# A change to a kernel

A Trainium2 kernel in Tile. Each change is traced through the code before it is run; then its result is given, and at the end why.

## The inputs

From the reference program:

~~~python
D_MODEL = 1024
BATCH = 1
SEQ = 1024
DEPTH = 1
D_SSM = 512
SSM_GROUP = 16
N_SSM_GROUPS = D_SSM // SSM_GROUP
SSM_STATE = 64
D_ATTN = D_MODEL - D_SSM
HEAD_DIM = 64
N_Q_HEADS = D_ATTN // HEAD_DIM
N_KV_HEADS = 2
Q_PER_KV = N_Q_HEADS // N_KV_HEADS
KV_DIM = N_KV_HEADS * HEAD_DIM
D_IN = D_SSM + D_ATTN + 2 * KV_DIM
WINDOW = 128
BLOCK = 128
N_BUCKETS = 32
MAX_DISTANCE = 128
D_FF = 2816
CONV_WIDTH = 3
N_MOD = 6
EPS = 1e-6
NEG_INF = -1e30
GRID_W = 64
CTX_LEN = 256
HG_DK = 128
HG_WIDTH = D_MODEL // 2
HG_HEADS = HG_WIDTH // HG_DK
HG_CHUNK = 64
SC_WIDTH = D_MODEL // 4
SC_TAPS = 3
SG_WIDTH = D_MODEL // 4
SG_HEADS = 4
SG_HEAD_DIM = SG_WIDTH // SG_HEADS
SG_CHUNK = 128
MIX_WIDTH = HG_WIDTH + SC_WIDTH + SG_WIDTH
HG_STATE_COLS = 3 * HG_WIDTH
IN_COLS = 5 * HG_WIDTH + 3 * SC_WIDTH + 2 * SG_WIDTH
ALPHA = (2 * DEPTH) ** 0.25
BETA = (8 * DEPTH) ** -0.25
TINY = 1e-30
O_Q = 3 * HG_WIDTH
O_G = 4 * HG_WIDTH
O_SC = 5 * HG_WIDTH
O_SG = O_SC + 3 * SC_WIDTH
def setup_inputs(seed=0):
    out = dict(first_inputs(seed))
    for name, value in second_inputs(seed + 1).items():
        if name != "x":
            out[name + "_2"] = value
    return out
def setup_inputs(seed=0):
    import zlib
    import numpy as np
    out = dict(_drawn_inputs(seed))
    spreads = {}
    factors = {'norm1_w': 3.841,
     'lam_re': 64.0,
     'lam_im': 29.76,
     'log_dt': 35.008,
     'ssm_b_re': 41.672,
     'ssm_b_im': 42.84,
     'ssm_c_re': 43.432,
     'ssm_c_im': 40.272,
     'b_glu': 8.0,
     'q_norm_w': 8.0,
     'k_norm_w': 8.0,
     'sinks': 173.711,
     'out_norm_ssm': 4.94,
     'out_norm_attn': 5.012,
     'norm2_w': 3.887,
     'conv_b': 8.0,
     'ctx_2': 85.911,
     'c_ctx_2': 5.48,
     'hg_norm_g_2': 2.819,
     'sg_ln_g_2': 2.716}
    for name, (base, spread) in spreads.items():
        noise = np.random.default_rng([zlib.crc32(name.encode()), seed]).standard_normal(out[name].shape)
        drawn = base * np.exp(spread * noise) if base else spread * noise
        out[name] = jnp.asarray(drawn.astype(out[name].dtype))
    for name, factor in factors.items():
        out[name] = (out[name] * factor).astype(out[name].dtype)
    return out
~~~

## The kernel

This version passes the check below. Parts that the changes do not touch are left out, as marked.

~~~python
import math
from contextlib import ExitStack
from itertools import cycle
import numpy as np
import concourse.bass as bass
import concourse.tile as tile
from concourse import mybir
F32 = mybir.dt.float32
F32R = mybir.dt.float32r
I32 = mybir.dt.int32
U8 = mybir.dt.uint8
AF = mybir.ActivationFunctionType
ALU = mybir.AluOpType
AX = mybir.AxisListType
P = 128
D = 1024
L = 1024
KT = D // P
NT = L // P
DFF = 2816
NF = DFF // P
PLAIN = 3
EPS = 1e-6
ALPHA = 2.0 ** 0.25
LEVELS = (64, 32, 16, 8, 4, 2, 1)
NEG = -1e30
LN_TINY = math.log(1e-30)
# ... lines 28 to 32 left out
MAGIC = 12582912.0
PI_LO = 3.1415925
COLS = [
# ... lines 36 to 42 left out
COL_AT = {}
# ... lines 44 to 47 left out
NCOL = _o
ROWS = ["bm2", "bm5", "ab2", "ab5", "ln1_g", "ln1_b", "ln2_g", "ln2_b", "sg", "sinks"]
class Net:
    def __init__(self, tc, es, ins, out):
        self.tc, self.nc, self.es, self.a, self.out = tc, tc.nc, es, ins, out
        pool = lambda name, **kw: es.enter_context(tc.tile_pool(name=name, bufs=1, **kw))
        self.cst = pool("cst")
        self.sm = pool("sm")
        self.act = pool("act")
        self.dr = pool("dr", space=bass.MemoryType.DRAM)
        self.w = pool("w")
        self.rawp = pool("raw", side="right")
        self.turn = False
        self.psctx, self.psn = {}, {}
    def col(self, name, i=0, n=1):
        o, _ = COL_AT[name]
        return self.cols[:, o + i:o + i + n]
    def pool(self, es, name, side=None):
        kw = {} if side is None else {"side": side}
        return es.enter_context(self.tc.tile_pool(name=name, bufs=1, **kw))
    def psum(self, layer=0, **roles):
        for k in sorted(self.psctx, reverse=True):
            if k >= layer:
                self.psctx.pop(k).close()
        self.psctx[layer] = es = self.es.enter_context(ExitStack())
        for r, n in roles.items():
            self.psn[r] = cycle([es.enter_context(self.tc.tile_pool(name=f"ps_{r}{j}", bufs=1, space=bass.MemoryType.PSUM))
                                 for j in range(n)])
    def pt(self, role, *shape):
        if callable(role):
            return role(*shape)
        n = 1024 if role.isupper() else 512
        return next(self.psn[role]).tile(list(shape) or [P, n], F32, tag=role, name="ps_" + role, bufs=1)
    def small(self, role, n=1, bufs=3):
        return self.sm.tile([P, n], F32, tag=role, name=role, bufs=bufs)
    def rstd(self, ss, scale):
        nc = self.nc
        nc.vector.tensor_scalar(ss, ss, scale, EPS, op0=ALU.mult, op1=ALU.add)
        nc.gpsimd.tensor_tensor(ss, ss, self.mhalf[:, 0:ss.shape[1]], op=ALU.pow)
    def raw(self, src, third=None):
        if third is None:
            t = self.rawp.tile([P, 1024], F32, tag="wr", name="wr", bufs=2)
        else:
            t = third.tile([P, 1024], F32, tag="wr3", name="wr", bufs=1)
        self.nc.sync.dma_start(t, src)
        return t
    def piece(self, src, row=None, ext=None):
        nc = self.nc
        pool, n, x = (self.w, 4, "") if ext is None else (*ext, "x")
        raw = self.raw(src)
        hi = pool.tile([P, 1024], F32R, tag="wh" + x, name="wh", bufs=n)
        lo = pool.tile([P, 1024], F32R, tag="wl" + x, name="wl", bufs=n)
        if row is not None:
            nc.vector.tensor_tensor(row[0](raw), row[0](raw), row[1], op=ALU.mult)
        self.split(hi, lo, raw)
        return hi, lo
    def split(self, hi, lo, x):
        self.nc.scalar.copy(hi, x)
        self.turn = not self.turn
        (self.nc.gpsimd if self.turn else self.nc.vector).tensor_sub(lo, x, hi.bitcast(F32))
    def split_on(self, eng, hi, lo, x):
        self.nc.scalar.copy(hi, x)
        return eng.tensor_sub(lo, x, hi.bitcast(F32))
    def gate_row(self, i):
        t = self.rawp.tile([P, D], F32, tag="grow", name="grow", bufs=1)
        self.nc.sync.dma_start(t, self.gates[i].partition_broadcast(P))
        return t
    def mm3(self, out, terms):
        n = 3 * len(terms)
        i = 0
        for lh, ll, rh, rl in terms:
            for a, b in ((lh, rh), (lh, rl), (ll, rh)):
                self.nc.tensor.matmul(out, a, b, start=i == 0, stop=i == n - 1)
                i += 1
    def new_act(self):
        return tuple(self.act.tile([P, KT, 512], F32R, tag="a16", name="a16", bufs=4) for _ in range(2))
    def gemm_T(self, out, w, src, kts=KT):
        self.mm3(out, [(w[0][:, k * P:(k + 1) * P], w[1][:, k * P:(k + 1) * P], src[0][:, k], src[1][:, k])
                       for k in range(kts)])
    def gemm_tok(self, out, ws, n, src, j, order=None):
        kk = 1024 // n
        w = lambda k, i: ws[k // kk][i][:, (k % kk) * n:(k % kk) * n + n]
        sl = slice(j * P, (j + 1) * P)
        self.mm3(out, [(src[0][:, k, sl], src[1][:, k, sl], w(k, 0), w(k, 1))
                       for k in order or range(len(ws) * kk)])
    def setup(self):
        nc, a = self.nc, self.a
        self.cols = self.cst.tile([P, NCOL], F32, name="cols")
        nc.sync.dma_start(self.cols, a["cols"])
        self.ident = self.cst.tile([P, P], F32, name="ident")
        nc.sync.dma_start(self.ident, a["ident"])
        self.ones = self.cst.tile([P, P], F32, name="ones")
        nc.vector.memset(self.ones, 1.0)
        self.mhalf = self.cst.tile([P, 32], F32, name="mhalf")
        nc.vector.memset(self.mhalf, -0.5)
        self.half = self.cst.tile([P, 1], F32, name="half")
        nc.vector.memset(self.half, 0.5)
        self.cact = self.cst.tile([P, 24], F32, name="cact")
# ... lines 146 to 149 left out
        self.gates = self.dr.tile([4, D], F32, name="gates")
        self.mods = {}
    def mod_col(self, name, half, acc, bias, role, plus_one=False, gain=None):
# ... lines 153 to 158 left out
        if name not in self.mods:
            self.mods[name] = self.cst.tile([P, KT], F32, name=f"mod_{name}")
        t = self.mods[name][:, 4 * half:4 * half + 4]
        nc.vector.tensor_add(t, ps, self.col(bias, 4 * half, 4))
        if plus_one:
            nc.vector.tensor_scalar(t, t, 1.0, None, op0=ALU.add)
        if gain is not None:
            nc.vector.tensor_mul(t, t, self.col(gain, 4 * half, 4))
    def mod_row(self, i, half, acc, bias, role):
        nc = self.nc
        r = ROWS.index(bias)
        sl = slice(half * 512, half * 512 + 512)
        b = self.sm.tile([1, 512], F32, tag="mrow", name="mrow", bufs=1)
        nc.sync.dma_start(b, self.a["rows"][r:r + 1, sl])
        ps = self.pt(role, 1, 512)
        nc.tensor.matmul(ps, self.ones[:, 0:1], acc, start=True, stop=True)
        nc.vector.tensor_add(b, b, ps)
        nc.sync.dma_start(self.gates[i:i + 1, sl], b)
    def mod_gate1(self, pool):
        nc = self.nc
        accs = [pool.tile([P, 512], F32, tag="pp", name="macc", bufs=2) for _ in range(2)]
        for k in range(KT):
            t = pool.tile([P, D], F32, tag="sb", name="mw", bufs=3)
            nc.sync.dma_start(t, self.a["w_mod"][k * P:(k + 1) * P, 2 * D:3 * D])
            s = self.cact[:, k:k + 1]
            for half, acc in enumerate(accs):
                th = t[:, half * 512:half * 512 + 512]
                if half:
                    nc.scalar.mul(th if k else acc, th, s)
                    if k:
                        nc.gpsimd.tensor_add(acc, acc, th)
                elif k == 0:
                    nc.vector.tensor_scalar(acc, th, s, None, op0=ALU.mult)
                else:
                    nc.vector.scalar_tensor_tensor(acc, th, s, acc, op0=ALU.mult, op1=ALU.add)
        return accs
    MODS_OUT = [("w_mod", 3, [0], "sh2", "bm3"), ("w_mod", 4, [0], "sc2", "bm4")]
    MODS_UP = [("w_mod", 5, 0, 1, "bm5"), ("ada_w", 0, 1, "sh_a", "ab0"), ("ada_w", 0, 2, "sh_a", "ab0"),
               ("ada_w", 1, 1, "sc_a", "ab1"), ("ada_w", 1, 2, "sc_a", "ab1")]
    MODS_DOWN = [("ada_w", 2, 1, 2, "ab2"), ("ada_w", 3, 1, "sh_b", "ab3"), ("ada_w", 4, 1, "sc_b", "ab4")]
    MODS_OUT2 = [("ada_w", 5, [1], 3, "ab5")]
    def mod_put(self, to, half, acc, bias, vec, role):
        if isinstance(to, int):
            self.mod_row(to, half, acc, bias, role)
        else:
            self.mod_col(to + ("c" if vec == 2 else ""), half, acc, bias, role, plus_one=to.startswith("sc"),
                         gain="norm2" if to == "sc2" else None)
    def mods_out(self, pool, plan, role):
        nc, v = self.nc, self.nc.vector
        for w, part, (vec,), to, bias in plan:
            accs = [pool.tile([P, 512], F32, tag="hT", name="macc", bufs=2) for _ in range(2)]
            for k in range(KT):
                t = pool.tile([P, D], F32, tag="xn", name="xn", bufs=4)
# ... lines 212 to 222 left out
    def mod_half(self, w, part, vec, half, acc, pool):
        nc, v = self.nc, self.nc.vector
        def load(k):
            t = pool.tile([P, 512], F32, tag="mw", name="mw", bufs=2)
            nc.sync.dma_start(t, self.a[w][k * P:(k + 1) * P, part * D + half * 512:part * D + half * 512 + 512])
            return t
        t = load(0)
        for k in range(KT):
            yield
# ... lines 232 to 236 left out
            if k < KT - 1:
                t = load(k + 1)
    def mods_up(self, role):
        for w, part, vec, to, bias in self.MODS_UP:
            for half in range(2):
                acc = self.mpool.tile([P, 512], F32, tag="macc", name="macc", bufs=1)
                yield from self.mod_half(w, part, vec, half, acc, self.mpool)
                self.mod_put(to, half, acc, bias, vec, role)
    def mods_down(self, accs, pool):
        self.sums = []
        for w, part, vec, to, bias in self.MODS_DOWN:
            for half in range(2):
                acc = accs[:, len(self.sums)]
                self.sums.append((to, half, acc, bias, vec))
                yield from self.mod_half(w, part, vec, half, acc, pool)
    def mods_end(self, ps):
        for j, (to, half, acc, bias, vec) in enumerate(self.sums):
            self.mod_put(to, half, acc, bias, vec,
                         lambda m, n: ps[0:m, 0:n] if n > 4 else ps[0:m, 4 * j:4 * j + 4])
    def moments(self, x, bn=None):
        nc = self.nc
        first = 0 if bn is None else 1
        if bn is None:
            bn = self.sm.tile([P, 2, 6], F32, tag="bn", name="bn", bufs=4)
        for h in range(first, 2):
            nc.vector.bn_stats(bn[:, h], x[:, h * 512:(h + 1) * 512])
        mv = self.small("mv", 2)
        nc.vector.bn_aggr(mv, bn)
        self.rstd(mv[:, 1:2], 1.0)
        return mv[:, 0:1], mv[:, 1:2]
# ... lines 267 to 281 left out
    def norm_affine(self, x, g, b, bn=None):
        m, r = self.moments(x, bn)
        self.nc.vector.scalar_tensor_tensor(x, x, m, g, op0=ALU.subtract, op1=ALU.mult)
        self.nc.vector.scalar_tensor_tensor(x, x, r, b, op0=ALU.mult, op1=ALU.add)
    def transpose_mod(self, tiles, act, scale, shift, htile, j0=0, role="tp"):
# ... lines 287 to 290 left out
        for i, k0 in enumerate(range(0, KT, kk)):
            if not groups:
                pair = self.pt(role[i % 2] if isinstance(role, tuple) else role), htile()
                groups = [[t[:, c:c + 512].rearrange("p (k n) -> p k n", k=kk) for t in pair]
# ... lines 295 to 309 left out
    def pipe(self, *stages):
        def done(i):
            for j in range(i, i + 1 if i < NT - 1 else NT + len(stages) - 1):
                for k, stage in enumerate(stages):
                    if 0 <= j - k < NT:
                        stage(j - k)
        return done
    def exp_acc(self, pool, out, x, n):
        v = self.nc.vector
        tl = lambda i: pool.tile([P, n], F32, tag=f"e{n}_{i}", name="e", bufs=1)
        y, nf, q, s = tl(0), tl(1), tl(2), tl(3)
        si = pool.tile([P, n], I32, tag=f"ei{n}", name="ei", bufs=1)
# ... lines 322 to 332 left out
    def sincos(self, pool, sn, cs, th, n):
        v = self.nc.vector
        tl = lambda i: pool.tile([P, n], F32, tag=f"sc{n}_{i}", name="sc", bufs=1)
# ... lines 336 to 346 left out
    def cmul(self, eng, outr, outi, ar, ai, br, bi, t0, t1, conj=False):
        eng.tensor_tensor(t0, ar, br, op=ALU.mult)
        eng.tensor_tensor(t1, ai, bi, op=ALU.mult)
        eng.tensor_tensor(outr, t0, t1, op=ALU.add if conj else ALU.subtract)
        eng.tensor_tensor(t0, ai, br, op=ALU.mult)
        eng.tensor_tensor(t1, ar, bi, op=ALU.mult)
        eng.tensor_tensor(outi, t0, t1, op=ALU.subtract if conj else ALU.add)
    def s5_small(self, pool):
        self.s5_buf = lambda r: pool.tile([P, 1152 if r == "C" else 1024], F32, tag="s5" + r, name="s5" + r, bufs=1)
        nc, v = self.nc, self.nc.vector
        s = self.s5 = {}
        tl = lambda n, w=16: s.setdefault(n, pool.tile([P, w], F32, name=f"s5_{n}"))
# ... lines 359 to 361 left out
        s["d"] = pool.tile([16, 32], F32, name="s5_d")
# ... lines 363 to 372 left out
        pw = s["pw"] = pool.tile([P, 2, 9, 16], F32, name="s5_pw")
# ... lines 374 to 377 left out
        t0 = pool.tile([P, 4, 16], F32, name="s5_t0")
        t1 = pool.tile([P, 4, 16], F32, name="s5_t1")
# ... lines 380 to 401 left out
    def s5_tables(self, pool, q):
# ... lines 403 to 406 left out
        raw = pool.tile([P, 4, 4, 16], F32, tag="s5raw", name="s5raw", bufs=1)
# ... lines 408 to 410 left out
        bb = pool.tile([P, 2, 4, 16], F32, tag="s5bb", name="s5bb", bufs=1)
        t0 = pool.tile([P, 4, 16], F32, tag="s5ta", name="s5ta", bufs=1)
        t1 = pool.tile([P, 4, 16], F32, tag="s5tb", name="s5tb", bufs=1)
        self.cmul(v, bb[:, 0], bb[:, 1], bre, bim, bc(s["fr"]), bc(s["fi"]), t0, t1)
        wc = pool.tile([P, 2, 4, 9, 16], F32, tag="s5wc", name="s5wc", bufs=1)
# ... lines 416 to 436 left out
        wint = pool.tile([P, 2, 4, P], F32, tag="s5win", name="s5win", bufs=1)
# ... lines 438 to 452 left out
        dd = pool.tile([16, 8, 16], F32, tag="s5dd", name="s5dd", bufs=1)
# ... lines 454 to 456 left out
        tt = pool.tile([P, 8, P], F32, tag="s5t", name="s5t", bufs=1)
# ... lines 458 to 461 left out
        e = pool.tile([P, 2, 4, P], F32, tag="s5e", name="s5e", bufs=1)
# ... lines 463 to 515 left out
    def block1_in(self):
# ... lines 517 to 524 left out
        xn = []
        def norm_half(h):
            for i in range(4 * h, 4 * h + 4):
                x = m0.tile([P, D], F32, tag="x", name="x", bufs=2)
                nc.sync.dma_start(x, a["x"][i * P:(i + 1) * P])
                t = m0.tile([P, D], F32, tag="xn", name="xn", bufs=8)
                self.norm_tile(x, t, "rms")
                xn.append(t)
        norm_half(0)
        self.s5_small(s5p)
        self.tables = self.s5_tables(s5p, 0)
        for half in range(2):
            ps = self.pt("g", 1, 512)
            acc = m0.tile([P, 512], F32, tag="macc", name="macc", bufs=2)
            w = [self.act.tile([P, KT, 512], F32, tag="a16", name="a16", bufs=4) for _ in range(2)]
# ... lines 540 to 549 left out
            row = m0.tile([1, 512], F32, tag="mrow0", name="mrow0", bufs=1)
# ... lines 551 to 554 left out
        htile = lambda: m0.tile([P, 512], F32, tag="hT", name="hT", bufs=3)
        norm_half(1)
        for h in range(2):
            self.aT.append(self.new_act())
            self.transpose_mod(xn[4 * h:4 * h + 4], self.aT[-1], self.mods["sc1"], self.mods["sh1"], htile)
        es.close()
        self.u_dr = self.dr.tile([4, P, 8, P], F32, name="u_dr")
        self.z_dr = self.dr.tile([4, P, 8, P], F32, name="z_dr")
# ... lines 563 to 572 left out
    def mixers(self):
        nc, v, a = self.nc, self.nc.vector, self.a
        mq = self.mq
        t2 = lambda r: mq.tile([P, 512], F32, tag="q" + r, name="q" + r, bufs=2)
# ... lines 577 to 583 left out
        def attend(s):
            if s < 2 * NT:
                self.attn_score(mq, s, qs, st)
            if 0 < s <= 2 * NT:
                self.attn_values(mq, t2, s - 1, st)
            if s > 2 and s % 2:
                self.attn_out(t2, (s - 3) // 2, st)
        ops = False
        for c in order:
# ... lines 593 to 609 left out
            if c == "Q":
                wq = wq or [self.piece(a["w_q"][k]) for k in range(4)]
                qs.append(self.q_tile(i, wq, old, t2))
            if c == "A":
                if not ops:
                    ops = True
                    self.psum(1, o=1)
                if i % 4 == 0 and len(self.aT) == i // 4:
                    self.aT.append(self.new_act())
                attend(2 * i)
                attend(2 * i + 1)
            if c == "G":
                while len(self.aT) < 2:
                    self.aT.append(self.new_act())
                self.glu(self.pool(gl, "m1g", "right"))
        attend(2 * NT)
# ... lines 626 to 628 left out
    def attn_setup(self, pool):
        self.kT = pool.tile([P, L], F32, name="kT")
        self.v = pool.tile([P, NT, P], F32, name="v")
        self.bias = pool.tile([P, 8, 256], F32, name="bias")
        self.sinks = pool.tile([P, 8], F32, name="sinks")
        r = ROWS.index("sinks")
        self.nc.sync.dma_start(self.sinks, self.a["rows"][r, 0:8].partition_broadcast(P))
        self.kw = pool.tile([P, 1], F32, name="kw")
        self.nc.vector.tensor_mul(self.kw, self.col("qn"), self.col("kn"))
        self.nc.vector.tensor_scalar(self.kw, self.kw, 0.125, None, op0=ALU.mult)
        self.attn_bias(pool)
# ... lines 640 to 654 left out
    def q_tile(self, i, w, act, t2):
# ... lines 656 to 670 left out
        q = self.mq.tile([P, 4, P], F32, tag="q", name="q", bufs=6)
        nc.scalar.copy(q, pt)
        return q
    def attn_bias(self, pool):
        nc, v, a = self.nc, self.nc.vector, self.a
        t2 = lambda t, n: pool.tile([P, 512], F32, tag=t, name="bs", bufs=n)
        wide = pool.tile([P, D], F32, tag="sb", name="bs", bufs=3)
        oh, rb = wide[0:32, 0:384], self.sm.tile([32, 8], F32, tag="rb", name="rb", bufs=1)
# ... lines 679 to 687 left out
        vec = self.dr.tile([8, 384], F32, name="bias_dr")
# ... lines 689 to 698 left out
    def attn_score(self, pool, s, qs, st):
# ... lines 700 to 708 left out
        st[s] = sb = pool.tile([P, 2, 2, 256], F32, tag="sb", name="sb", bufs=3)
# ... lines 710 to 730 left out
    def attn_values(self, pool, t2, s, st):
        nc, v = self.nc, self.nc.vector
        b, j2 = s // 2, s % 2
        nb = min(b + 1, 2)
        sb = st.pop(s)
        if j2 == 0:
            st["po"] = self.pt("o", P, 8, 64)
        po = st["po"]
        for j in range(2):
            pt = self.pt("tp", P, 2, 2, P)
            pts = pool.tile([P, 2, 2, P], F32, tag="pp", name="pp", bufs=2)
            for e in range(2):
                for kk in range(nb):
                    nc.tensor.transpose(pt[:, e, kk], sb[:, e, j, kk * P:(kk + 1) * P], self.ident)
            nc.scalar.copy(pts[:, :, 0:nb], pt[:, :, 0:nb])
            for e in range(2):
                for kk in range(nb):
                    nc.tensor.matmul(po[:, 4 * e + 2 * j2 + j], pts[:, e, kk],
                                     self.v[:, b - nb + 1 + kk, 64 * e:64 * e + 64],
                                     start=kk == 0, stop=kk == nb - 1)
        if j2:
            den = st.pop(("den", b))
            v.reciprocal(den, den)
            st["o", b] = o = t2("n")
            v.tensor_tensor(o.rearrange("p (h d) -> p h d", h=8), po,
                            den[:, :, None].to_broadcast([P, 8, 64]), op=ALU.mult)
    def attn_out(self, t2, b, st):
        nc, v = self.nc, self.nc.vector
        o, sq = st.pop(("o", b)), t2("s")
        ss = self.small("sso")
        nc.scalar.activation(sq, o, AF.Square, accum_out=ss)
        self.rstd(ss, 1.0 / 512)
        v.tensor_scalar(o, o, ss, None, op0=ALU.mult)
        pt = self.pt("tp", P, 4, P)
        for kt in range(4):
            nc.tensor.transpose(pt[:, kt], o[:, kt * P:(kt + 1) * P], self.ident)
        m = t2("s").rearrange("p (k t) -> p k t", k=4)
        v.tensor_tensor(m, pt, self.col("on_attn", 0, 4)[:, :, None].to_broadcast([P, 4, P]), op=ALU.mult)
        hi, lo = (t[:, 4:8, (b % 4) * P:(b % 4 + 1) * P] for t in self.aT[b // 4])
        nc.scalar.copy(hi, m)
        nc.gpsimd.tensor_sub(lo, m, hi.bitcast(F32))
    def glu(self, pool):
        nc, v, a = self.nc, self.nc.vector, self.a
        zp = [tuple(t[:, 0:4] for t in self.aT[n]) for n in range(2)]
        z = []
        for q in range(4):
            z.append(pool.tile([P, 1024], F32, tag="z", name="z", bufs=4))
            nc.sync.dma_start(z[q], self.z_dr[q].rearrange("p t c -> p (t c)"))
            for n in range(2):
                sl = slice(n * 512, n * 512 + 512)
                nc.scalar.copy(zp[n][0][:, q], z[q][:, sl])
                nc.gpsimd.tensor_sub(zp[n][1][:, q], z[q][:, sl], zp[n][0][:, q].bitcast(F32))
        hb = self.small("hb", 4)
        v.tensor_scalar(hb, self.col("b_glu", 0, 4), 0.5, None, op0=ALU.mult)
        w = [self.piece(a["w_glu"][i]) for i in range(2)]
        tot = pool.tile([P, 1024], F32, tag="tot", name="tot", bufs=1)
        for m in range(4):
            wm = [t.rearrange("p (m f) -> p m f", m=2)[:, m % 2] for t in w[m // 2]]
            for n in range(2):
                sl = slice(n * 512, n * 512 + 512)
                ps = self.pt("s5")
                self.gemm_T(ps, wm, zp[n], 4)
                sg = pool.tile([P, 512], F32, tag="sg", name="sg", bufs=2)
                nc.scalar.activation(sg, ps, AF.Tanh, bias=hb[:, m:m + 1], scale=0.5)
                v.scalar_tensor_tensor(z[m][:, sl], sg, 1.0, z[m][:, sl], op0=ALU.add, op1=ALU.mult)
                sq = tot[:, sl] if m == 0 else pool.tile([P, 512], F32, tag="sq", name="sq", bufs=2)
                nc.scalar.activation(sq, z[m][:, sl], AF.Square)
                if m:
                    nc.gpsimd.tensor_add(tot[:, sl], tot[:, sl], sq)
        ssp = self.pt("s5", P, NT)
        for t in range(NT):
            nc.tensor.matmul(ssp[:, t:t + 1], tot[:, t * P:(t + 1) * P], self.ones[:, 0:1], start=True, stop=True)
        ss = self.small("ss8", 8)
        v.tensor_copy(ss, ssp)
        self.rstd(ss, 0.25 / 512)
        v.tensor_scalar(ss, ss, 0.5, None, op0=ALU.mult)
        fs = []
        for n in range(2):
            dg = pool.tile([P, 4, P], F32, tag="sq", name="dg", bufs=2)
            v.tensor_tensor(dg, self.ident[:, None, :].to_broadcast([P, 4, P]),
                            ss[:, 4 * n:4 * n + 4, None].to_broadcast([P, 4, P]), op=ALU.mult)
            fs.append(self.pt("s5", P, 4, P))
            nc.tensor.matmul(fs[n], self.ones, dg, start=True, stop=True)
        for m in range(4):
            for n in range(2):
                zt = z[m].rearrange("p (t c) -> p t c", t=8)[:, 4 * n:4 * n + 4]
                v.scalar_tensor_tensor(zt, zt, self.col("on_ssm", m), fs[n], op0=ALU.mult, op1=ALU.mult)
            for n in range(2):
                zv = z[m].rearrange("p (t c) -> p c t", t=8)[:, 64 * n:64 * n + 64]
                hi, lo = (t[:, m].rearrange("p (c t) -> p c t", t=8) for t in self.aT[n])
                self.split(hi, lo, zv)
    def out_gemm(self, pool, name, gate, xs_in, done, order, alpha=None, step=iter(()), act_in=None):
        nc, v = self.nc, self.nc.vector
        g = self.gate_row(gate)
        def load(nh):
            gh = g[:, None, nh * 512:nh * 512 + 512].to_broadcast([P, 2, 512])
            ws = {}
            for q in dict.fromkeys(k // 2 for k in order):
                ws[q] = self.piece(self.a[name][4 * nh + q], (lambda t: t.rearrange("p (k n) -> p k n", k=2), gh),
                                   (pool, 4) if nh else None)
                if act_in and nh == 0:
                    act_in(2 * q)
                    act_in(2 * q + 1)
            return ws
        ws = [load(0)]
        for nh, i in [(0, 0), (0, 1), (0, 2), (0, 3), (1, 0), (1, 1), (1, 2), (1, 3), *((h, i) for i in range(4, NT) for h in (0, 1))]:
            xo = self.xs[i][:, nh * 512:nh * 512 + 512]
            if nh == 0 and xs_in(i) is not None:
                nc.sync.dma_start(self.xs[i], xs_in(i))
            ps = self.pt("g")
            self.gemm_tok(ps, ws[nh], 512, self.aT[i // 4], i % 4, order)
            if alpha is None:
                v.tensor_add(xo, xo, ps)
            else:
                v.scalar_tensor_tensor(xo, xo, alpha, ps, op0=ALU.mult, op1=ALU.add)
            if nh:
                done(i)
            elif i < 4:
                for _ in range(4):
                    next(step, None)
                if i == 1:
                    ws.append(load(1))
    def block1_out(self):
        nc, a = self.nc, self.a
        self.psum(1, m=1)
        self.m2 = self.es.enter_context(ExitStack())
        self.mpool = self.pool(self.m2, "mods", "right")
        es = ExitStack()
        xs_pool = self.pool(es, "xs", "right")
        self.xs = [xs_pool.tile([P, D], F32, name=f"xs{i}") for i in range(NT)]
        self.x1_dr = self.dr.tile([NT, P, D], F32, name="x1_dr")
        pool = self.pool(es, "ln2")
        turn2 = cycle([(pool, "hT"), (self.mpool, "mw")])
        def htile():
            p, tag = next(turn2)
            return p.tile([P, 512], F32, tag=tag, name=tag, bufs=2)
        new, xn = [], []
        def norm(i):
            nc.sync.dma_start(self.x1_dr[i], self.xs[i])
            xn.append(pool.tile([P, D], F32, tag="xn", name="xn", bufs=4))
            self.norm_tile(self.xs[i], xn[i], "rms")
        def turn(i):
            if i % 4 == 0:
                new.append(self.new_act())
            if i % 2:
                self.transpose_mod(xn[i - 1:i + 1], new[-1], self.mods["sc2"], self.mods["sh2"], htile, i % 4 - 1, ("s5", "tp"))
        self.out_gemm(pool, "w_out", 0, lambda i: a["x"][i * P:(i + 1) * P], self.pipe(norm, turn),
                      (4, 5, 6, 7, 0, 1, 2, 3), step=self.mods_out(pool, self.MODS_OUT, "m"))
        self.aT = new
        es.close()
    def ffn(self, up, down, gate, act_fn, x_dr, setup, done, slots, step=iter(()), alpha=None, mods=False, end_up=lambda: None):
        g_dr = [self.dr.tile([P, L], F32, name=f"g{p}_{up}") for p in range(NF)]
        self.up_proj(up, act_fn, g_dr, step, mods)
        end_up()
        self.down_proj(down, gate, g_dr, x_dr, setup, done, slots, alpha, mods)
    def mm_half(self, out, w, o, bh, bl, start=True, stop=True):
        i = 0
        for k in range(4):
            wh, wl = (t[:, o + k * P:o + (k + 1) * P] for t in w)
            for a, b in ((wh, bh[:, k]), (wh, bl[:, k]), (wl, bh[:, k])):
                self.nc.tensor.matmul(out, a, b, start=start and i == 0, stop=stop and i == 11, skip_group_check=True)
                i += 1
    def behind(self, ins, step):
        with self.tc.issue_after(ins.ins):
            next(step, None)
    def up_proj(self, up, act_fn, g_dr, step, mods):
        nc, v, g = self.nc, self.nc.vector, self.nc.gpsimd
        es = ExitStack()
        tt = self.pool(es, "tt")
        first = self.pool(es, "up0", "right")
        pool = self.pool(es, "up", "right")
        T2, T3, T4 = (tuple(tt.tile([P, 4, 512], F32R, name=f"T{j}{x}") for x in "hl") for j in (2, 3, 4))
        B = [tuple(t[:, 4 * r:4 * r + 4] for t in self.aT[n]) for r in range(2) for n in range(2)]
        B11, B12, B21, B22 = B
        T1, T1f = B12, []
        spare = lambda: (self.mpool if mods else pool).tile([P, 512], F32, tag="macc", name="t1", bufs=1)
        stile = lambda: first.tile([P, 4, 512], F32, tag="S", name="S", bufs=1)
        turn = cycle((None, None, first))
        gtile = lambda: pool.tile([P, L], F32, tag="gt", name="gt", bufs=2)
        def plain(p, order):
            ws = [self.piece(self.a[up][p, part]) for part in range(2)]
            u, gt = self.pt("U"), gtile()
            gs = [self.pt(r) for r in "yv"]
            for n in order:
                self.gemm_T(u[:, n * 512:n * 512 + 512], ws[0], self.aT[n])
                self.gemm_T(gs[n], ws[1], self.aT[n])
                nc.scalar.copy(gt[:, n * 512:n * 512 + 512], gs[n])
            return u, gt
        def sums():
            T1f.extend(pool.tile([P, 512], F32, tag=n, name="t1", bufs=b) for n, b in (("u2", 2), ("u2", 2), ("u4", 1)))
            T1f.append(spare())
            for k in (slice(0, 2), slice(2, 4)):
                f = lambda t, x: t[x][:, k].bitcast(F32)
                t3, t2 = (pool.tile([P, L], F32, tag=n, name="t" + n, bufs=b).rearrange("p (k t) -> p k t", k=2)
                          for n, b in (("cv1", 1), ("cv0", 2)))
                g.tensor_sub(t3, f(B22, 0), f(B12, 0))
                g.tensor_add(t3, t3, f(B22, 1))
                g.tensor_sub(t3, t3, f(B12, 1))
                self.split_on(g, T3[0][:, k], T3[1][:, k], t3)
                for j in range(k.start, k.stop):
                    h, l = ([t[x][:, j].bitcast(F32) for x in range(2)] for t in (B12, B11))
                    v.tensor_sub(T1f[j], h[0], l[0])
                    v.tensor_add(T1f[j], T1f[j], h[1])
                    v.tensor_sub(T1f[j], T1f[j], l[1])
                for b, t in ((B22, T2), (B21, T4)):
                    if b is B22:
                        for j in range(2):
                            v.tensor_sub(t2[:, j], b[0][:, k.start + j].bitcast(F32), T1f[k.start + j])
                    else:
                        v.tensor_sub(t2, f(b, 0), t2)
                    v.tensor_add(t2, t2, f(b, 1))
                    self.split_on(v, t[0][:, k], t[1][:, k], t2)
        def put_t1():
            for k in range(4):
                self.split_on(v, T1[0][:, k], T1[1][:, k], T1f[k])
        def prep(p):
            rv, rg = (self.raw(self.a[up][p, part], next(turn)) for part in range(2))
            A11, A12, A21, A22 = rv[:, 0:512], rv[:, 512:1024], rg[:, 0:512], rg[:, 512:1024]
            S = stile()
            def slot(*xs):
                w = [self.w.tile([P, 1024], F32R, tag=t, name=t, bufs=4) for t in ("wh", "wl")]
                o = 0
                for x in xs:
                    n = x.shape[-1]
                    self.split_on(g, w[0][:, o:o + n], w[1][:, o:o + n], x)
                    o += n
                return w
# ... lines 958 to 966 left out
        def seven(p):
            a, b, c, d = prep(p)
            U, y, z, gt = self.pt("U"), self.pt("y"), self.pt("v"), gtile()
            X, Z = U[:, 0:512], U[:, 512:1024]
            u2 = pool.tile([P, 512], F32, tag="u2", name="u2", bufs=2)
            u4 = pool.tile([P, 512], F32, tag="u4", name="u4", bufs=1)
            self.mm_half(X, a, 0, *B11, stop=False)
            nc.scalar.copy(u2, X)
            self.mm_half(y, a, 512, *T2)
            self.behind(v.tensor_add(u2, u2, y), step)
            self.mm_half(z, b, 0, *T3, stop=False)
            self.behind(v.tensor_add(u4, u2, z), step)
            self.mm_half(Z, b, 512, *T1, stop=False)
            self.behind(v.tensor_add(gt[:, 512:1024], u4, Z), step)
            self.mm_half(X, c, 0, *B21, start=False)
            self.mm_half(z, c, 512, *T4, start=False)
            self.behind(v.tensor_add(gt[:, 0:512], u2, z), step)
            self.mm_half(Z, d, 0, *B22, start=False)
            ins = v.tensor_add(Z, u2, Z)
            if p % 4 == 0:
                self.behind(ins, step)
            return U, gt
        def act(p, us):
            nc.scalar.dma_start(g_dr[p], act_fn(pool, p, us))
# ... lines 991 to 1000 left out
        act(NF - 1, last)
        for _ in step:
            pass
        es.close()
    def down_proj(self, down, gate, g_dr, x_dr, setup, done, slots, alpha, mods):
# ... lines 1006 to 1011 left out
        with self.tc.high_priority(offset=200):
            g = self.gate_row(gate)
        raw = lambda: rpool.tile([P, 1024], F32, tag="rx", name="rx", bufs=3)
        NQ = NF // 2
        step = iter(())
        def load(nh, q):
            gh = g[:, None, nh * 512:nh * 512 + 512].to_broadcast([P, 2, 512])
            r = self.raw(self.a[down][nh * NQ + q])
            w = [self.w.tile([P, 1024], F32R, tag=t, name=t, bufs=4) for t in ("wh", "wl")]
            r2 = r.rearrange("p (k n) -> p k n", k=2)
            self.behind(v.tensor_tensor(r2, r2, gh, op=ALU.mult), step)
            self.split_on(nc.gpsimd, *w, r)
            hs = []
            for p in (2 * q, 2 * q + 1):
                r = raw()
                nc.sync.dma_start(r, g_dr[p])
                h, l = (inner.tile([P, L], F32R, tag=t, name=t, bufs=6) for t in ("gh", "gl"))
                self.behind(self.split_on(v, h, l, r), step)
                hs.append((h, l))
            return w, hs
        def product(ps, i, q, w, hs):
            sl = slice(i * P, (i + 1) * P)
            j = 0
            for x, (h, l) in enumerate(hs):
                wh, wl = (t[:, x * 512:x * 512 + 512] for t in w)
                for a, b in ((h, wh), (h, wl), (l, wh)):
                    nc.tensor.matmul(ps, a[:, sl], b, start=q == 0 and j == 0, stop=q == NQ - 1 and j == 5,
                                     skip_group_check=True)
                    j += 1
        def put(ps, i, nh):
            xo = self.xs[i][:, nh * 512:nh * 512 + 512]
            if alpha is not None:
                v.scalar_tensor_tensor(xo, xo, alpha, ps, op0=ALU.mult, op1=ALU.add)
            else:
                v.tensor_add(xo, xo, ps)
        self.bnx = bn = pool.tile([P, NT, 2, 6], F32, tag="bnx", name="bnx", bufs=1)
        for nh in range(2):
            ps = [self.pt("d") for _ in range(NT)]
            if nh == 0:
                with self.tc.high_priority(offset=200):
                    two = [load(0, q) for q in range(2)]
                for tiles in (slots[:6], slots[6:]):
                    for q in range(2):
                        for i in tiles:
                            product(ps[i], i, q, *two[q])
                lo = self.act.tile([P, KT, 512], F32R, tag="a16", name="a16", bufs=4).bitcast(F32)
                lo = lo.rearrange("p (i k) t -> p i (k t)", i=4)
                hi = pool.tile([P, 4, D], F32, tag="xs", name="xs", bufs=1)
                self.xs = [lo[:, i] for i in range(4)] + [hi[:, i] for i in range(4)]
                if mods:
                    accs = self.act.tile([P, KT, 512], F32R, tag="a16", name="a16", bufs=4).bitcast(F32)
                    step = self.mods_down(accs, pool)
            late = NQ - 3 if nh else NQ
            for q in range(0 if nh else 2, late):
                w, hs = load(nh, q)
                if nh == 0 and q < 6:
                    for i in ((q - 2) * 2, (q - 2) * 2 + 1):
                        nc.sync.dma_start(self.xs[i], x_dr[i])
                for i in slots:
                    product(ps[i], i, q, w, hs)
                    if q == NQ - 1:
                        put(ps[i], i, 0)
                        v.bn_stats(bn[:, i, 0], self.xs[i][:, 0:512])
            if nh:
                for _ in step:
                    pass
                setup(pool, raw, ps)
                three = [load(1, q) for q in range(late, NQ)]
                for i in range(NT):
                    for q in range(late, NQ):
                        product(ps[i], i, q, *three[q - late])
                    put(ps[i], i, 1)
                    if mods and i == 3:
                        self.mods_end(ps[3])
                    done(i)
        es.close()
    def gate1(self, pool, p, us):
        nc, v = self.nc, self.nc.vector
        ts = []
        for part in range(2):
            m = part * NF + p
            wt = lambda j: self.col("conv_w", j * 44 + m)
            t = pool.tile([P, L], F32, tag=f"cv{part}", name="cv", bufs=2 - part)
            nc.scalar.activation(t, us[part], AF.Identity, bias=self.col("conv_b", m), scale=wt(2))
            for j, s in ((1, 1), (0, 2)):
                v.scalar_tensor_tensor(t[:, s:], us[part][:, :L - s], wt(j), t[:, s:], op0=ALU.mult, op1=ALU.add)
            ts.append(t)
        nc.scalar.activation(ts[1], ts[1], AF.Silu)
        v.tensor_mul(ts[0], ts[0], ts[1])
        return ts[0]
    def gate2(self, pool, p, us):
        nc, v = self.nc, self.nc.vector
        wt = lambda j: self.col("fconv_w", j * NF + p)
        t = pool.tile([P, L], F32, tag="cv0", name="cv", bufs=2)
# ... lines 1106 to 1118 left out
    def block1_ffn(self):
        nc = self.nc
        self.x_dr = self.dr.tile([NT, P, D], F32, name="x_dr")
        new, xn, tiles = [], [], {}
        def setup(pool, raw, ps):
            free, tags = cycle(ps[0:3]), cycle(("hT", "mw"))
            own = lambda: pool.tile([P, 1024], F32, tag="xn", name="xn", bufs=1)
            four = cycle((raw, raw, raw, own))
            tiles.update(raw=lambda: next(four)(), ps=lambda: next(free),
                         h=lambda: pool.tile([P, 512], F32, tag=next(tags), name="hT", bufs=2))
        def norm(i):
            nc.sync.dma_start(self.x_dr[i], self.xs[i])
            xn.append(tiles["raw"]())
            self.norm_tile(self.xs[i], xn[i], "ln", act=True, bn=self.bnx[:, i])
        def turn(i):
            if i % 4 == 0:
                new.append(self.new_act())
            if i % 2:
                self.transpose_mod(xn[i - 1:i + 1], new[-1], self.mods["sc_a"], self.mods["sh_a"], tiles["h"],
                                   i % 4 - 1, tiles["ps"])
# ... lines 1139 to 1142 left out
    def block2_in(self):
# ... lines 1144 to 1149 left out
        self.mix_dr = self.dr.tile([KT, P, L], F32, name="mix_dr")
        self.v_dr = self.dr.tile([NT, P, 512], F32, name="v_dr")
        es = ExitStack()
        t3 = self.pool(es, "m3a")
        self.ctxT = tuple(pool.tile([P, KT, 256], F32R, name="ctxT" + s) for s in "hl")
        xn = []
        for i in range(2):
            x = t3.tile([P, D], F32, tag="cx", name="cx", bufs=2)
            nc.sync.dma_start(x, a["ctx"][i * P:(i + 1) * P])
            self.norm_tile(x, x, "ln")
            xn.append(x)
        self.transpose_mod(xn, self.ctxT, self.mods["sc_ac"], self.mods["sh_ac"],
                           lambda: t3.tile([P, 512], F32, tag="hT", name="hT", bufs=2))
        self.vc = pool.tile([P, 2, 512], F32, name="vc")
        wi = [self.piece(a["w2_i"][k]) for k in range(4)]
        for i in range(NT + 2):
# ... lines 1166 to 1171 left out
            if i % 2 == 0:
                t = self.rawp.tile([P, 2, 512], F32, tag="grow", name="vo", bufs=1)
# ... lines 1174 to 1181 left out
    def spatial_gate(self, pool):
        nc, v, a = self.nc, self.nc.vector, self.a
        r = ROWS.index("sg")
        lng = pool.tile([P, 512], F32, tag="lng", name="lng", bufs=1)
        nc.sync.dma_start(lng, a["rows"][r, 0:512].partition_broadcast(P))
        ws = pool.tile([P, 4, P], F32, tag="sgw", name="sgw", bufs=1)
        nc.sync.dma_start(ws, a["sg_w"])
        w = [self.piece(a["w2_sg"][k]) for k in range(4)]
        for half in range(2):
            us = pool.tile([P, 4, 256], F32, tag="us", name="us", bufs=1)
            vs = pool.tile([P, 4, 256], F32, tag="vs", name="vs", bufs=1)
            for j in range(4):
# ... lines 1194 to 1196 left out
                bn = self.sm.tile([P, 4, 6], F32, tag="bn4", name="bn4", bufs=2)
                mv = self.sm.tile([P, 4, 2], F32, tag="mv4", name="mv4", bufs=2)
# ... lines 1199 to 1210 left out
            mo = pool.tile([P, 4, 256], F32, tag="mo", name="mo", bufs=1)
            for g in range(4):
                cs = slice(64 * g, 64 * g + 64)
                ps = self.pt("lv", P, 4, 64)
                nc.tensor.matmul(ps, ws[:, g], vs[:, :, cs], start=True, stop=True)
                v.scalar_tensor_tensor(mo[:, :, cs], ps, self.col("sg_b", g), us[:, :, cs], op0=ALU.add, op1=ALU.mult)
            for kt in range(2):
# ... lines 1218 to 1220 left out
                t = pool.tile([P, 512], F32, tag="sgo", name="sgo", bufs=2)
                nc.scalar.copy(t, ps.rearrange("p j t -> p (j t)"))
                self.mix_out(6 + kt, t, slice(half, half + 1))
    def gemm_Z(self, src):
        w = self.piece(src)
        ps = self.pt("Z")
        for n in range(2):
            self.gemm_T(ps[:, n * 512:n * 512 + 512], w, self.aT[n])
        return w, ps
# ... lines 1230 to 1232 left out
        _, ps = self.gemm_Z(a["w2_sc"][m, 1])
        pr = full("lf")
        nc.scalar.copy(pr, ps)
        _, ps = self.gemm_Z(a["w2_sc"][m, 2])
# ... lines 1237 to 1241 left out
        _, ps = self.gemm_Z(a["w2_sc"][m, 0])
# ... lines 1243 to 1246 left out
    def log_gate(self, z, t, lk):
        nc, v = self.nc, self.nc.vector
        nc.scalar.copy(lk, z)
        v.scalar_tensor_tensor(t, lk, -1.0, lk, op0=ALU.mult, op1=ALU.max)
        nc.scalar.activation(t, t, AF.Tanh, scale=0.5)
        nc.scalar.activation(t, t, AF.Ln, bias=self.half, scale=0.5)
        v.scalar_tensor_tensor(t, lk, 0.0, t, op0=ALU.min, op1=ALU.add)
        v.tensor_sub(lk, t, lk)
        nc.gpsimd.tensor_scalar(t, t, LN_TINY, None, op0=ALU.max)
    def hgrn(self, pool, ctx):
        nc, v, g, a = self.nc, self.nc.vector, self.nc.gpsimd, self.a
        lev = pool.tile([P, len(LEVELS), P], U8, name="lev")
        keep = pool.tile([P, L], U8, name="keep")
        v.memset(keep, 1.0)
        v.memset(keep.rearrange("p (c t) -> p c t", t=P)[:, :, 0:1], 0.0)
        full = lambda n, b=1: pool.tile([P, L], F32, tag=n, name=n, bufs=b)
        half = lambda n, b=1: pool.tile([P, 512], F32, tag=n, name=n, bufs=b)
# ... lines 1264 to 1267 left out
        for h in range(4):
# ... lines 1269 to 1309 left out
            S = [pool.tile([P, 8, P], F32, tag=f"S{r}", name="S", bufs=1) for r in range(2)]
            nc.scalar.copy(S[0][:, 0], st[:, 0])
            nc.scalar.copy(S[1][:, 7], st[:, 1])
            if h == 3:
# ... lines 1314 to 1316 left out
                self.xs = [xs_pool.tile([P, D], F32, name=f"xs{i}") for i in range(5)]
                for i in range(5):
                    nc.sync.dma_start(self.xs[i], self.x_dr[i])
            _, zq = self.gemm_Z(a["w2_h"][h, 2])
            q = full("q")
# ... lines 1322 to 1326 left out
            vh = pool.tile([P, 8, P], F32, tag="vh", name="vh", bufs=1)
            nc.sync.dma_start(vh, self.v_dr[:, :, hs].rearrange("c s v -> s c v"))
            dec = self.sm.tile([P, 2, 8], F32, tag="dec", name="dec", bufs=2)
# ... lines 1330 to 1368 left out
    def gla_scores(self, pool, lev, gla, n):
        nc, v, g = self.nc, self.nc.vector, self.nc.gpsimd
        half = lambda t: pool.tile([P, 512], F32, tag=t, name=t, bufs=2)
# ... lines 1372 to 1399 left out
    def gla_out(self, pool, h, n, gla, pt, tot, vh, S, og):
        nc, v, g = self.nc, self.nc.vector, self.nc.gpsimd
        half = lambda t, k=1: pool.tile([P, 512], F32, tag=t, name=t, bufs=k)
# ... lines 1403 to 1423 left out
        tp = self.pt("tp", P, 4, P)
# ... lines 1425 to 1430 left out
    def mix_out(self, k, t, ns=slice(0, 2)):
        if k in self.mix_late:
            for i, n in enumerate(range(2)[ns]):
                self.split(self.aT[n][0][:, k], self.aT[n][1][:, k], t[:, 512 * i:512 * i + 512])
        else:
            self.nc.sync.dma_start(self.mix_dr[k, :, ns.start * 512:ns.stop * 512], t)
    def row(self, pool, n):
        t = pool.tile([P, D], F32, name=n)
        self.nc.sync.dma_start(t, self.a["rows"][ROWS.index(n)].partition_broadcast(P))
        return t
    def block2_out(self):
        nc, v, a = self.nc, self.nc.vector, self.a
        self.psum(tp=4, g=4)
        es = ExitStack()
        xs_pool = self.pool(es, "xs")
        self.xs += [xs_pool.tile([P, D], F32, name=f"xs{i}") for i in range(5, NT)]
        self.x2_dr = self.dr.tile([NT, P, D], F32, name="x2_dr")
        pool = self.pool(es, "ln4")
        htile = lambda: pool.tile([P, 512], F32, tag="hT", name="hT", bufs=2)
        def mix_in(k):
            if k not in self.mix_late:
                t = self.raw(self.mix_dr[k])
                for n in range(2):
                    self.split(self.aT[n][0][:, k], self.aT[n][1][:, k], t[:, n * 512:n * 512 + 512])
        new, xn, ln = [], [], []
        def norm(i):
            if i == 0:
                ln.extend(self.row(pool, n) for n in ("ln1_g", "ln1_b"))
            self.norm_affine(self.xs[i], *ln)
            nc.sync.dma_start(self.x2_dr[i], self.xs[i])
        def norm2(i):
            xn.append(pool.tile([P, D], F32, tag="xn", name="xn", bufs=4))
            self.norm_tile(self.xs[i], xn[i], "ln", act=True)
        def turn(i):
            if i % 4 == 0:
                new.append(self.new_act())
            if i % 2:
                self.transpose_mod(xn[i - 1:i + 1], new[-1], self.mods["sc_b"], self.mods["sh_b"], htile, i % 4 - 1)
# ... lines 1469 to 1473 left out
    def block2_ffn(self):
        nc = self.nc
        ln = []
        def setup(pool, raw, ps):
            ln.extend(self.row(pool, n) for n in ("ln2_g", "ln2_b"))
        def put(i):
            self.norm_affine(self.xs[i], *ln, bn=self.bnx[:, i])
            nc.sync.dma_start(self.out[0, i * P:(i + 1) * P], self.xs[i])
        self.psum(U=3, y=1, v=1)
        self.ffn("f_up", "f_down", 3, self.gate2, self.x2_dr, setup, put, (2, 3, 4, 5, 6, 7, 0, 1), alpha=ALPHA)
    def run(self):
        self.setup()
        self.block1_in()
        self.mixers()
        self.block1_out()
        self.block1_ffn()
        self.block2_in()
        self.block2_out()
        self.block2_ffn()
def _stat(w):
    k, m = w.shape
    return w.reshape(k // P, P, m // P, P).transpose(2, 1, 0, 3).reshape(m // P, P, k)
def _mov(w, n, kk):
    k, m = w.shape
    t = w.reshape(k // (P * kk), kk, P, m // n, n).transpose(3, 0, 2, 1, 4)
    return t.reshape(-1, P, kk * n)
def _bucket(n):
    n = np.maximum(n, 0)
    log_part = np.log(np.maximum(n, 1) / 16) / math.log(128 / 16)
    large = np.minimum(16 + (log_part * 16).astype(np.int32), 31)
    return np.where(n < 16, n, large).astype(np.int32)
def _arrays(i):
# ... lines 1506 to 1509 left out
    parts = {
# ... lines 1511 to 1515 left out
        "qn": np.tile(i["q_norm_w"][0], 2)[:, None], "kn": np.tile(i["k_norm_w"][0], 2)[:, None],
# ... lines 1517 to 1521 left out
    }
    rows = np.zeros((len(ROWS), D), np.float32)
    rows[0], rows[1], rows[2], rows[3] = b_mod[2], b_mod[5], ada_b[2], ada_b[5]
    for j, n in enumerate(("ln1_g_2", "ln1_b_2", "ln2_g_2", "ln2_b_2")):
        rows[4 + j] = i[n][0]
    rows[8, 0:256], rows[8, 256:512] = i["sg_ln_g_2"][0], i["sg_ln_b_2"][0]
    rows[9, 0:8] = i["sinks"][0]
    pg = lambda t: t.reshape(16, 2, 64, *t.shape[2:]).swapaxes(0, 1).swapaxes(1, 2).reshape(P, 16, *t.shape[2:])
    gp = lambda t: pg(np.reshape(t, (32, 64) + t.shape[3:]))
# ... lines 1531 to 1545 left out
    return {
        "cols": np.concatenate([parts[n] for n, _ in COLS], axis=1), "rows": rows,
        "ident": np.eye(P, dtype=np.float32), "flip": np.eye(P, dtype=np.float32)[::-1],
        "onehot": onehot, "band": band, "levels": np.stack(lev, axis=1).astype(np.float32).reshape(P, -1),
# ... lines 1550 to 1565 left out
def _body(tc, ins, out):
    with ExitStack() as es:
        Net(tc, es, ins, out).run()
_OUTS = [((1, L, D), "float32")]
def kernel(**inputs):
# ... lines 1571 to 1574 left out
    for name, a in _arrays({k: np.asarray(v) for k, v in inputs.items()}).items():
        a = np.ascontiguousarray(a)
        arrays[f"in_{name}"] = a
        args[name] = nc.dram_tensor(f"in_{name}", a.shape, mybir.dt.from_np(a.dtype), kind="ExternalInput").ap()
    shape, dtype = _OUTS[0]
    out = nc.dram_tensor("out_0", shape, mybir.dt.from_np(np.dtype(dtype)), kind="ExternalOutput").ap()
# ... lines 1581 to 1585 left out
~~~

## The check

Each version is built for the chip and then run in the instruction-level simulator with its race detector on. The run must end, and the outputs must be finite and agree with the reference within bounds. A version can fail by a data race, a semaphore race, a deadlock, NaN or inf, wrong values, a read of memory that it has not written, or a refusal by the build. The simulator fills memory that was never written with NaN and refuses most reads of bytes that still belong to an earlier tile. Tile gives a tile its slot at its first write; tiles of one tag take their slots in the order in which the code first writes them, while other ready work may be reordered; a deadlock over slots is found when the kernel is built.

## Change 1, to the kernel above

~~~diff
--- before.py
+++ after.py
@@ -832,24 +832,28 @@
                     act_in(2 * q)
                     act_in(2 * q + 1)
             return ws
+        def rows(i):
+            if xs_in(i) is not None:
+                nc.sync.dma_start(self.xs[i], xs_in(i))
         ws = [load(0)]
+        for i in range(2):
+            rows(i)
+        ws.append(load(1))
         for nh, i in [(0, 0), (0, 1), (0, 2), (0, 3), (1, 0), (1, 1), (1, 2), (1, 3), *((h, i) for i in range(4, NT) for h in (0, 1))]:
             xo = self.xs[i][:, nh * 512:nh * 512 + 512]
-            if nh == 0 and xs_in(i) is not None:
-                nc.sync.dma_start(self.xs[i], xs_in(i))
+            if nh == 0 and i > 1:
+                rows(i)
             ps = self.pt("g")
             self.gemm_tok(ps, ws[nh], 512, self.aT[i // 4], i % 4, order)
             if alpha is None:
                 v.tensor_add(xo, xo, ps)
             else:
                 v.scalar_tensor_tensor(xo, xo, alpha, ps, op0=ALU.mult, op1=ALU.add)
+            if nh == 0 and i < 4:
+                for _ in range(4 if alpha is None else 2):
+                    next(step, None)
             if nh:
                 done(i)
-            elif i < 4:
-                for _ in range(4):
-                    next(step, None)
-                if i == 1:
-                    ws.append(load(1))
     def block1_out(self):
         nc, a = self.nc, self.a
         self.psum(1, m=1)
~~~

### Trace

1. The diff, in order.
 - A helper `rows(i)` wraps the load of `self.xs[i]` from `xs_in(i)`. It touches the residual tiles and the sync queue.
 - `rows(0)` and `rows(1)` run after `load(0)`, before the loop. `ws.append(load(1))` follows them. It touches tag `wr` (2 slots), tags `whx` and `wlx` (4 slots each), and reads `g` (tag `grow`).
 - In the loop, the row load remains only for `nh == 0 and i > 1`.
 - The advances of `step` move before `done(i)`. Their number is 4 where `alpha is None`, otherwise 2, for i = 0 to 3.
 - The old `elif` branch, with its four advances and `load(1)` at i = 1, goes away.

2. Row loads: is each tile filled once, before its add? The loop order is (0,0), (0,1), (0,2), (0,3), (1,0) to (1,3), then (0,4), (1,4), up to (0,7), (1,7). Tiles 0 and 1 are loaded before the loop. Tiles 2 and 3 are loaded at (0,2) and (0,3). Tiles 4 to 7 are loaded at (0,4) to (0,7). Each load precedes `v.tensor_add(xo, xo, ps)` in code, and the dependency that Tile tracks on `self.xs[i]` makes the vector add wait for the DMA. In block 1 the tiles are separate names in `xs_pool`, so no slot rotates. The `xs_in` for block 2 is in left-out lines; `hgrn` loads tiles 0 to 4 itself, and calling `xs_in(i)` at another time changes only the place of the same DMA. No tile is loaded twice or missed.

3. Is `ws[1]` valid on first use? Before, `ws` had length 2 from the end of trip (0,1), and the first `ws[nh]` with nh = 1 is at (1,0). Now it has length 2 before the loop. The dictionary is keyed by q from `k // 2`, so for order (4,5,6,7,0,1,2,3) the keys are 2, 3, 0, 1. `gemm_tok` with n = 512 has kk = 2 and reads `ws[k // 2]`, keys 0 to 3. The indices agree.

4. Does the early `load(1)` run out of slots? `load(0)` takes four slots each of `wh` and `wl` in `self.w`. `load(1)` passes `(pool, 4)`, so its four pieces go to `whx` and `wlx`, four slots each, and none waits for the matmuls that read `load(0)`. For `wr` there are two slots and eight pieces: in block 1 piece 2 takes the slot of piece 0, whose last readers are the scalar copy and the subtraction in `split`, both earlier in code. At the last piece, number 7, the slot is that of piece 5, again released by its own split. No piece needs a release from later code, so the sync queue has no cycle.

5. Can the gate row be overwritten under `load(1)`? `g` has tag `grow`, one slot, written once at the head of `out_gemm`. All its readers are the multiplies in the two loads. The next writer of `grow` in the printed lines is outside this call. Reading it earlier only frees it earlier. In block 2 `act_in` runs only with `nh == 0`, so `mix_in` still shares `wr` in the same order, ahead of `load(1)`.

6. Do `load(1)` and the `mods_out` work compete for a tag? The printed part of `mods_out` uses `hT` with two slots and `xn` with four. `load(1)` uses `whx`, `wlx` and `wr`. The swap of their code order leaves the first-write order inside each tag as it was. `norm` also uses `xn`, and `htile` uses `hT`; both begin at (1,0), after the last advance at (0,3), so that order holds as well. Space is not altered, since no tag gains a slot.

7. Moving the advances above `done(i)`: do they meet? `done` runs only for nh = 1 and the advances only for nh = 0. No single trip runs both, so the interchange has no effect. Their position after the add to `xo` in the same trip is as before.

8. Does the smaller number of advances leave a generator unfinished? `block1_out` is printed without `alpha`, so it keeps 4 times 4 = 16. The block 2 call is left out; if it passes `alpha`, it drops from 16 to 4 times 2 = 8. The apparent work there is `MODS_OUT2`, one plan writing gate row 3, which `down_proj` reads through `self.gate_row(gate)`. An unfinished plan would leave DRAM row 3 unwritten, so this count decides much.

9. The yields of `mods_out` are in left-out lines, but a bound follows from block 1. There, `MODS_OUT` has two plans over the same loop `for k in range(KT)`. Nothing after the 16 advances drains the generator: `out_gemm` keeps no other `next`, and `block1_out` is printed whole. Yet `turn` reads both `self.mods["sc2"]` and `self.mods["sh2"]`, the two results, in a version that passes. Therefore 16 advances carry two plans through their final `mod_put`.

10. With y yields per plan, two cases arise. If the final put comes before the plan's last yield, 2y is at most 16, so y is at most 8 and one plan is done by advance 8. If it comes after, 2y + 1 is at most 16, so y is at most 7 and one plan is done by advance y + 1, at most 8. In both cases 8 suffice for one plan of the same loop. A yield count depending on `vec` being 1 instead of 0 would evade this, and nothing printed suggests one.

11. Engine and PSUM neighbours: `load(1)` now adds its scalar copies, vector multiplies and alternating GpSimd or vector subtractions ahead of the first evacuations. All operands are SBUF, so the GpSimd part meets the rule in the Trainium skill (PSUM) that GpSimd cannot reach PSUM. `self.turn` keeps alternating, and either engine gives the same subtraction. The evacuations wait behind more vector work, while the matmuls wait for `g` slots through Tile; that costs time only.

12. Weighing: the row loads, weight slots, gate row and tag orders all close on printed lines. The riskiest access is the read of `gates[3]` after eight advances, closed by the count that block 1 demands of the same generator. The remaining doubt is the left-out block 2 call and the left-out yields. The forecast is that the version passes.

Verdict before the run: it passes the check (chance of passing: 88 in 100).

### Result

The version passed the check.

## Why change 1 passed

A near version deadlocked:

~~~text
DeadlockException: Deadlock detected!
Tile mrow_14579 (needed by I-14580, InstDMACopy from kernel.py::172) is waiting for a slot of tag 'mrow' (without tag= or offset=, a tile's tag is its name) of pool 'sm' (bufs=1); all of that tag's slots are held by mrow_14573.
Tile hT_14389 (needed by I-14392, InstActivation from kernel.py::301) is waiting for a slot of tag 'hT' (without tag= or offset=, a tile's tag is its name) of pool 'ln4' (bufs=2); all of that tag's slots are held by macc_14249, macc_14250.
Tile wr_15462 (needed by I-15463, InstDMACopy from kernel.py::92) is waiting for a slot of tag 'wr3' of pool 'up0' (bufs=1); all of that tag's slots are held by wr_15322.
[cut]
~~~

From that version to this one:

~~~diff
--- before.py
+++ after.py
@@ -850,9 +850,7 @@
             else:
                 v.scalar_tensor_tensor(xo, xo, alpha, ps, op0=ALU.mult, op1=ALU.add)
-            if alpha is None and nh == 0 and i < 4:
-                for _ in range(4):
+            if nh == 0 and i < 4:
+                for _ in range(4 if alpha is None else 2):
                     next(step, None)
-            if alpha is not None and i >= 4:
-                next(step, None)
             if nh:
                 done(i)
~~~

The weak place is pool `ln4` in block 2. `mods_out` takes both slots of tag `hT` for its accumulators (name `macc`) and its weight rows from `xn` (four slots). The transposes behind `done(i)` take `hT` through `htile`, and `norm2` takes `xn`.

The near version advanced the generator once on each trip with `i >= 4`, nh 0 and 1: eight advances, mixed with the `done(i)` calls. The message shows the result: `hT_14389` waits while `macc_14249, macc_14250` hold both slots. Unfinished accumulators keep the slots, and `mrow_14573` is held too, likely because its add needs the matmul on an accumulator. The closing edge is likely the PSUM tag `tp`: the `mod_row` matmul that reads an accumulator needs a `tp` slot, and the transposes' PSUM tiles hold those until their activations get `hT`. The message printed does not show that edge, and some of it is cut.

The deciding rule is the task's: tiles of one tag are first written in code order. The line `if nh == 0 and i < 4:` now puts all eight advances, two per trip, on (0,0) to (0,3), before any `done(i)`, which needs nh = 1. The accumulators can therefore finish before a transpose asks for `hT`. The kernel before the change was protected the same way, by its `elif i < 4:` branch.

On a chip. No chip run of this version is shown, and a pass in the simulator leaves that open.

The trace in hindsight. Step 6 decided it: the advances end at (0,3), before norm and transpose work asks for `xn` or `hT`. It did not see the hold-and-wait that the near version shows, and step 12 named `gates[3]` as the riskiest access instead. One phrase in step 6 is false: "both begin at (1,0)". In block 1 `turn` is the second stage and calls `transpose_mod` only for odd i, so `hT` is first taken at (1,2); in block 2 `xn` belongs to `norm2`, not to `norm`. Steps 8 to 10 rested on left-out yields and the left-out block 2 call. The pass fits eight advances being enough there, though the unseen call could also drain the rest.

To carry over. When a change moves generator advances in a loop that also runs norms and transposes, list the tags both share and check that the generator's accumulators are finished before the other work first takes those slots.
